# A change to a kernel

A Trainium2 kernel in raw Bass. Each change is traced through the code before it is run; then its result is given, and at the end why.

## The inputs

From the reference program:

~~~python
D_MODEL = 1024
BATCH = 1
SEQ = 256
DEPTH = 1
DEC_BATCH = 8
DEC_SEQ = 1
PAST_LEN = 1024
PAGE_SIZE = 128
CONV_WIDTH = D_MODEL // 4
CONV_K = 3
ATTN_HEAD_DIM = 64
ATTN_HEADS = (D_MODEL - CONV_WIDTH) // ATTN_HEAD_DIM
ATTN_WIDTH = ATTN_HEADS * ATTN_HEAD_DIM
D_MIX = CONV_WIDTH + ATTN_WIDTH
D_IN_PROJ = 3 * CONV_WIDTH + 3 * ATTN_WIDTH
DILATED_PATTERNS = ((128, 1), (512, 4), (2048, 16))
WINDOW_MAX = max(w for w, _ in DILATED_PATTERNS)
ATTN_SCALE = 1.0 / math.sqrt(ATTN_HEAD_DIM)
N_BUCKETS = 32
MAX_DISTANCE = WINDOW_MAX
MEM_TOKENS = 256
MEM_HEADS = 4
MEM_HEAD_DIM = D_MODEL // MEM_HEADS
MEM_WIDTH = MEM_HEADS * MEM_HEAD_DIM
MEM_SCALE = 1.0 / math.sqrt(MEM_HEAD_DIM)
N_EXPERTS = 32
TOP_K = 4
D_FF = D_MODEL
SWIGLU_LIMIT = 7.0
SWIGLU_ALPHA = 1.702
EXPERT_BLOCK = 128
LN_EPS = 1e-5
DEEPNORM_ALPHA = (2 * DEPTH) ** 0.25
DEEPNORM_BETA = (8 * DEPTH) ** -0.25
NEG_INF = -1e30
kernel_name = 'hymba_conv_dilated_attn_moe_decoder_step'
~~~

The reference program's inputs, by name, type and shape:

~~~text
x_prompt: float32 [1, 256, 1024]
x_sample: float32 [8, 1, 1024]
mem_prompt: float32 [1, 256, 1024]
cache_win_k: float32 [1, 8, 1024, 12, 64]
cache_win_v: float32 [1, 8, 1024, 12, 64]
state_conv: float32 [1, 8, 2, 256]
cache_mem_k: float32 [1, 8, 256, 4, 256]
cache_mem_v: float32 [1, 8, 256, 4, 256]
rel_bias_table: float32 [32, 12]
w_in: float32 [1, 1024, 3072]
w_conv: float32 [1, 3, 256]
w_out: float32 [1, 1024, 1024]
ln1_g: float32 [1, 1024]
ln1_b: float32 [1, 1024]
w_mem_q: float32 [1, 1024, 1024]
w_mem_k: float32 [1, 1024, 1024]
w_mem_v: float32 [1, 1024, 1024]
w_mem_o: float32 [1, 1024, 1024]
ln2_g: float32 [1, 1024]
ln2_b: float32 [1, 1024]
w_router: float32 [1, 1024, 32]
b_router: float32 [1, 32]
w_gate_up: float32 [1, 32, 1024, 2048]
b_gate_up: float32 [1, 32, 2048]
w_down: float32 [1, 32, 1024, 1024]
b_down: float32 [1, 32, 1024]
ln3_g: float32 [1, 1024]
ln3_b: float32 [1, 1024]
~~~

## The kernel

This version passes the check below. Parts that the changes do not touch are left out, as marked.

~~~python
import math
from contextlib import ExitStack
import numpy as np
import concourse.bass as bass
from concourse import mybir
F32 = mybir.dt.float32
BF16 = mybir.dt.bfloat16
F32R = mybir.dt.float32r
I32 = mybir.dt.int32
ALU = mybir.AluOpType
ACT = mybir.ActivationFunctionType
AX = mybir.AxisListType
P = 128
D = 1024
DC = D // P
NP_ = 256
NS = 8
T = NP_ + NS
TCH = [(0, P), (P, P), (2 * P, NS)]
# ... lines 20 to 27 left out
NX = 32
TOPK = 4
SLOTS = 64
# ... lines 31 to 55 left out
def constants():
# ... lines 57 to 60 left out
    own = np.zeros((P, NS * H))
# ... lines 62 to 73 left out
    at, off = {}, 0
    for k, v in parts.items():
        at[k] = (off, v.shape[1])
# ... lines 77 to 97 left out
def decoder_layer(nc, x_prompt, x_sample, mem_prompt, cache_win_k, cache_win_v, state_conv, cache_mem_k,
                  cache_mem_v, rel_bias_table, w_in, w_conv, w_out, ln1_g, ln1_b, w_mem_q, w_mem_k, w_mem_v,
                  w_mem_o, ln2_g, ln2_b, w_router, b_router, w_gate_up, b_gate_up, w_down, b_down, ln3_g,
                  ln3_b, const, y_prompt, y_sample, o_wk, o_wv, o_conv, o_mk, o_mv, o_sk, o_sv, o_sconv):
    ctx = ExitStack()
    with ctx:
        def sem(name):
            return ctx.enter_context(nc.semaphore(name))
        ring = ctx.enter_context(nc.sbuf_tensor("ring", [P, RING, 2048], F32))
        LATE = 2 * AW + H * 256 + 2 * D + 2 * 512 + 2 * 512
        ARENA = 28590 - LATE
        arena = ctx.enter_context(nc.sbuf_tensor("arena", [P, ARENA], F32))
        with ExitStack() as early:
            x_split = early.enter_context(nc.sbuf_tensor("x_split", [P, 2, DC, T], F32R))
            w_split = early.enter_context(nc.sbuf_tensor("w_split", [P, 2, 2, 1024], F32R))
        assert 2 * DC * T + 4 * 1024 <= LATE
        late = ctx.enter_context(nc.sbuf_tensor("late", [P, LATE], F32))
        nswi = ctx.enter_context(nc.sbuf_tensor("nswi", [1, 4], I32))
        ps = ctx.enter_context(nc.psum_tensor("ps", [P, 8, 512], F32))
        psf = ps[:, :, :].rearrange("p b n -> p (b n)")
        scratch_bias = nc.dram_tensor("scratch_bias", [H, P, 384], F32, kind="Internal").ap()
        scratch_q = nc.dram_tensor("scratch_q", [NS, AW], F32, kind="Internal").ap()
        scratch_mq = nc.dram_tensor("scratch_mq", [NS, D], F32, kind="Internal").ap()
# ... lines 121 to 126 left out
        def view(a, *dims):
            n = int(np.prod(dims))
            v = arena[:, a:a + n] if a < ARENA else late[:, a - ARENA:a - ARENA + n]
            if len(dims) == 2:
                return v.rearrange("p (a b) -> p a b", a=dims[0])
            if len(dims) == 3:
                return v.rearrange("p (a b c) -> p a b c", a=dims[0], b=dims[1])
            return v
# ... lines 135 to 139 left out
        ident = con("ident")
# ... lines 141 to 143 left out
        def tiny(n):
            a = cut[0]
            cut[0] += n
            assert cut[0] <= 700
            return small[:, a:a + n]
        a_xT = region(DC * T)
        xT = view(a_xT, DC, T)
# ... lines 151 to 157 stand in the diff
        ks_nat = view(a_proj, AW)
        vs_nat = view(a_proj + AW, AW)
        knat = view(a_proj + V0 * T, 2, AW)
        a_mix = region(DC * T)
        mixT = view(a_mix, DC, T)
# ... lines 163 to 165 left out
        memk_nat = view(a_xh, 2, D)
        qs_nat = view(a_xh + 2 * D, D)
# ... lines 168 to 175 left out
        a_memv = region(2 * D)
        memv = view(a_memv, 2, D)
        a_lg = region(2 * 512)
        lg = view(a_lg, 2, 512)
        a_pt = region(2 * 512)
        pt = view(a_pt, 2, 512)
# ... lines 182 to 187 stand in the diff
        selfw = view(a_bias + 264 + 256, 128)
        avs = view(a_bias + 264 + 384, 2, D)
        stT = tiny(2 * 16).rearrange("p (c n) -> p c n", c=2)
        us = tiny(2 * NS).rearrange("p (c b) -> p c b", c=2)
        ul = tiny(2 * 2).rearrange("p (c k) -> p c k", c=2)
        wc = tiny(6).rearrange("p (k c) -> p k c", k=3)
        gcol = [tiny(DC) for _ in range(2)]
        bcol = [tiny(DC) for _ in range(2)]
        mx, nm, sm, rs = (tiny(4).rearrange("p (a b) -> p a b", a=2) for _ in range(4))
        ssm = tiny(8)
        stats = tiny(36).rearrange("p (t n) -> p t n", t=3)
        mv = tiny(6).rearrange("p (t n) -> p t n", t=3)
        rstd = tiny(6).rearrange("p (t n) -> p t n", t=3)
        tab = tiny(H)
        tab8 = tiny(NS * H)
        bsm = tiny(2 * H).rearrange("p (c h) -> p c h", c=2)
        brc = tiny(1)
        bself = tiny(1)
        warm = tiny(2)
        sself = tiny(1)
        dself = tiny(H)
# ... lines 209 to 214 stand in the diff
        u2 = view(m0 + 1536, 512)
        sg_ = view(m0 + 2048, 512)
        act_ = view(m0 + 2560, 512)
        actT = view(m0 + 3072, 4, P)
        yb = view(m0 + 3584, 2, 512)
        wr = view(m0 + 4608, DC, NX)
# ... lines 221 to 230 stand in the diff
        lgTs = view(m2 + 768, T)
        top8 = view(m2 + 768 + T, 3, 8)
        left, rsum = (view(m2 + 792 + T + 3 * i, 3) for i in range(2))
        cmax, over, lim4 = view(m2 + 798 + T, 1), view(m2 + 799 + T, 1), view(m2 + 800 + T, 4)
        assert 804 + T <= 2 * AW
        extra = [view(a, 2048) for a in (a_memT, a_memv, a_lg, a_bias + D)]
        yo = view(a_bias, 3, D)
# ... lines 238 to 249 left out
        s_zero = sem("s_zero")
# ... lines 251 to 254 left out
        s_xhi = sem("s_xhi")
        s_xlo = sem("s_xlo")
        s_whi = sem("s_whi")
# ... lines 258 to 263 stand in the diff
        s_bt = sem("s_bt")
        s_bt_out = sem("s_bt_out")
        s_bscr = sem("s_bscr")
# ... lines 267 to 306 left out
        s_sq = sem("s_sq")
        s_xh = sem("s_xh")
        s_lt = sem("s_lt")
# ... lines 310 to 316 stand in the diff
        s_low = sem("s_low")
        s_nsw = sem("s_nsw")
        s_yo = sem("s_yo")
        s_g3d = sem("s_g3d")
        dve_own = sem("dve_own")
        e_sel = sem("e_sel")
        e_selg = sem("e_selg")
        e_sb = sem("e_sb")
# ... lines 325 to 423 left out
        def _(sp):
            sp.dma_start(ident, const[:, 0:P]).then_inc(s_ident, 16)
            for j in range(2):
# ... lines 427 to 429 left out
                if j == 0:
                    sp.dma_start(xh[0:NS, 2, :], x_sample.rearrange("b s d -> (b s) d")).then_inc(s_ident, 16)
            sp.dma_start(cst[:, P:NCONST], const[:, P:NCONST]).then_inc(s_const, 16)
            sp.dma_start(tab[0:NX, :], rel_bias_table).then_inc(s_const, 16)
            sp.dma_start(xh[0:2 * NS, 0, 0:CW], state_conv[0].rearrange("b k c -> (b k) c")).then_inc(s_const, 16)
# ... lines 435 to 459 left out
            def item_load(e0, m):
                e, i = e0 + m // PER_EXPERT, m % PER_EXPERT
                dst, done = expert_slot(m), expert_landed(m)
                if i < 8:
                    src = gate_rows[bass.ds(e, 1), i * P:(i + 1) * P, :].rearrange("a p n -> (a p) n")
                    sp.dma_start(dst, src).then_inc(done, 16)
                else:
                    src = down_rows[bass.ds(e, 1), (i - 8) * 2 * P:(i - 7) * 2 * P, :].rearrange(
# ... lines 468 to 500 left out
            with sp.Fori(1, NX // 4) as r:
# ... lines 502 to 504 left out
            with sp.If(rounds > NX // 4):
                with sp.Fori(NX // 4, rounds) as r:
# ... lines 507 to 518 left out
            sp.wait_ge(s_stored, 16 * 5)
            sp.wait_ge(s_kvst, 16 * 4)
            sp.wait_ge(s_mst, 16 * 2)
        @block.gpsimd
# ... lines 523 to 531 stand in the diff
                for k in range(3):
                    pool.dma_start(wc[:, k, :], w_conv[0, k].rearrange("(c p) -> p c", p=P)).then_inc(s_par, 16)
                for g, b, gc, bc in ((ln1_g, ln1_b, gcol[0], bcol[0]), (ln2_g, ln2_b, gcol[1], bcol[1])):
# ... lines 535 to 541 stand in the diff
            def spread(kind, src, width, i, done):
                n = AT[(kind, i)]
                reader_done(pool, n - RING)
                dst = ring[:, n % RING, 0:2 * width].rearrange("p (b n) -> p b n", b=2)
                pool.dma_start(dst, src[2 * i:2 * i + 2].unsqueeze(0).broadcast_to((P, 2, width))).then_inc(
                    done, 16)
            def products(kq, kk, width, b):
# ... lines 549 to 552 left out
                nc.gpsimd.tensor_tensor(k, k, q.unsqueeze(1).broadcast_to((P, 2, width)), ALU.mult).then_inc(
# ... lines 554 to 587 left out
            for i in MEM_PAIRS:
                spread("mqb", scratch_mq, D, i, s_mq[i])
            for b in BY_POOL:
                products("mqb", "mk", D, b)
            pool.wait_ge(s_kvst, 64)
            pool.dma_start(wr, w_router[0].rearrange("(c p) e -> p c e", p=P)).then_inc(s_late, 16)
            pool.wait_ge(s_dn, 56)
            pool.dma_start(g3[:, 0, :], ln3_g.broadcast_to((P, D))).then_inc(s_g3, 16)
# ... lines 596 to 601 stand in the diff
            nc.gpsimd.tensor_tensor(y1, y1, g3[:, 0, :], ALU.mult).then_inc(s_y1, 1)
            pool.wait_ge(s_y1, 1)
            nc.gpsimd.tensor_tensor(y1, y1, g3[:, 1, :], ALU.add).then_inc(s_y1, 1)
        @block.scalar
        def _(act):
            for c in range(DC):
                act.wait_ge(s_xT, c + 1)
# ... lines 609 to 614 stand in the diff
            def high_part(p):
                if p >= WPIECES:
                    return
# ... lines 618 to 621 left out
                nc.scalar.copy(w_hi[p % 2], win_piece(p)).then_inc(s_whi, 1)
            high_part(0)
            for g in range(6):
                for p in range(4 * g, 4 * g + 4):
# ... lines 626 to 631 stand in the diff
            def expo(h, wide_):
                act.wait_ge(s_nm, h + 1)
                b = h % 2
                parts = ((0, 256), (256, 512)) if wide_ else ((0, 128), (128, 384))
                for c, (a, z) in enumerate(parts):
# ... lines 637 to 639 left out
            def pt_out(h, n):
# ... lines 641 to 643 left out
                nc.scalar.copy(pt[:, h % 2, 0:n], ps[:, 6, 0:n]).then_inc(s_pt_out, 1)
            def av_out(h):
                act.wait_ge(s_av, h + 1)
                r = E * (h % 2)
                nc.scalar.copy(mixT[r:r + E, 2 + h // 2, 0:NP_], ps[r:r + E, 7, 0:NP_]).then_inc(s_av_out, 1)
# ... lines 649 to 669 left out
            def sample_av_out(k, width):
                for g in range(2):
                    act.wait_ge(s_sav, 2 * k + g + 1)
                    nc.scalar.copy(avs[:, g, 0:width], psf[:, 2048 + 1024 * g:2048 + 1024 * g + width]).then_inc(
                        s_sav_out, 1)
            def layer_norm(k):
                for t, (_, n) in enumerate(TCH):
# ... lines 677 to 679 left out
                    nc.scalar.activation(xh[0:n, t, :], psf[0:n, 512 * ROWB[t]:512 * ROWB[t] + D], ACT.Identity,
                                         bias=mv[0:n, t, 1:2], scale=rstd[0:n, t, 1:2]).then_inc(s_xh, 1)
                for c in range(0, DC, 2):
                    act.wait_ge(s_lt, DC * k + c + 1)
                    nc.scalar.activation(xT[:, c, :], ps[:, 2 + c % 4, 0:T], ACT.Identity, bias=bcol[k][:, c:c + 1],
                                         scale=gcol[k][:, c:c + 1]).then_inc(s_lt_out, 1)
            def last_layer_norm():
                for i, t in enumerate(LORDER):
                    n = TCH[t][1]
                    act.wait_ge(s_var, 6 + i + 1)
                    nc.scalar.activation(rstd[0:n, t, 0:1], rstd[0:n, t, 0:1], ACT.Sqrt).then_inc(s_sq, 1)
                    if i == 0:
                        act.wait_ge(s_mr, 6 + 1)
                        nc.scalar.activation(yo[0:n, t, :], psf[0:n, 512 * LASTB[t]:512 * LASTB[t] + D],
# ... lines 694 to 709 left out
            for n in range(40, 48):
                dense_out(n, mqT[:, n - 40, :], T, 1.0 / 16)
            for h in range(H, H + MH + 2):
# ... lines 713 to 716 left out
                if h >= H + 2:
                    act.wait_ge(s_av, h - 1)
                    j = h - 2 - H
                    nc.scalar.copy(mixT[:, 2 * j:2 * j + 2, 0:NP_],
# ... lines 721 to 724 left out
            sample_av_out(1, D)
            nc.scalar.activation(warm[:, 1:2], con("ones")[:, 0:1], ACT.Sqrt)
            layer_norm(1)
# ... lines 728 to 734 stand in the diff
            act.sem_inc(e_yb, 1)
            act.sem_inc(e_at_out, 1)
            pairs_but_one = act.value_load(nswi[0:1, 3:4], min_val=15, max_val=79)
            act.wait_ge(e_gx, 1)
            nc.scalar.copy(xTe, ps[:, 6:8, :].rearrange("p b (c n) -> p (b c) n", n=P)).then_inc(e_gx_out, 1)
            def pair(it, last=False):
                for a in range(2):
                    act.wait_ge(e_g2, 2 * it + (a + 1))
                    nc.scalar.activation(sg_, g2, ACT.Sigmoid, scale=1.702).then_inc(e_sig, 1)
                    if a == 1 and not last:
                        act.wait_ge(e_gx, it + 2)
                        nc.scalar.copy(xTe, ps[:, 6:8, :].rearrange("p b (c n) -> p (b c) n", n=P)).then_inc(
                            e_gx_out, 1)
                    act.wait_ge(e_at, 2 * it + (a + 2))
                    nc.scalar.copy(actT, ps[:, 2, :].rearrange("p (q n) -> p q n", q=4)).then_inc(e_at_out, 1)
                act.wait_ge(e_dn, 2 * it + 2)
                if last:
                    nc.scalar.copy(yb[:, 0, :], ps[:, 4, :]).then_inc(e_yb, 1)
                else:
                    nc.scalar.copy(yb, ps[:, 4:6, :]).then_inc(e_yb, 1)
# ... lines 755 to 759 left out
        def _(dve):
            own = [0]
            def link(ins):
                own[0] += 1
                ins.then_inc(dve_own, 1)
                dve.wait_ge(dve_own, own[0])
            dve.wait_ge(s_const, 48)
            def low_parts(p0, p1):
                for p in range(p0, p1):
                    if p % 2 == 0:
                        arrived(dve, ("win", p // 2))
                    dve.wait_ge(s_whi, p + 1)
                    if p >= 2:
                        piece_used(dve, p - 2)
                    nc.vector.tensor_tensor(w_lo[p % 2], win_piece(p), w_hi[p % 2].bitcast(F32),
                                            ALU.subtract).then_inc(s_wlo, 1)
            for c in range(DC):
                dve.wait_ge(s_xhi, c + 1)
                nc.vector.tensor_tensor(x_lo[c], xT[:, c, :], x_hi[c].bitcast(F32), ALU.subtract).then_inc(s_xlo, 1)
# ... lines 779 to 784 stand in the diff
            nc.vector.tensor_copy(bsm, ps[:, 5, 0:2 * H].rearrange("p (c h) -> p c h", c=2)).then_inc(s_bt_out, 1)
            nc.vector.tensor_copy(bself[0:NS * H, :], ps[0:NS * H, 5, 32:33]).then_inc(s_bt_out, 1)
            nc.vector.tensor_copy(stT, ps[:, 6, 0:32].rearrange("p (c n) -> p c n", c=2)).then_inc(s_bt_out, 1)
            def rows_out(k, dst, n, width):
# ... lines 789 to 795 stand in the diff
            dve.wait_ge(s_par, 16 * 8)
            dve.wait_ge(s_bt_out, 4)
            u = proj[:, GC0:GC0 + 2, :]
            link(nc.vector.tensor_tensor(u, u, proj[:, HH0:HH0 + 2, :], ALU.mult))
            nc.vector.tensor_copy(us, u[:, :, NP_:T]).then_inc(s_conv, 1)
            nc.vector.tensor_copy(ul, u[:, :, NP_ - 2:NP_]).then_inc(s_conv, 1)
            link(nc.vector.tensor_scalar(mixT[:, 0, :], u[:, 0, :], wc[:, 2, 0:1], None, ALU.mult))
            low_parts(18, 19)
            link(nc.vector.tensor_scalar(mixT[:, 1, :], u[:, 1, :], wc[:, 2, 1:2], None, ALU.mult))
            for tap, back in ((1, 1), (0, 2)):
                for c in range(2):
                    o = mixT[:, c, back:NP_]
                    link(nc.vector.scalar_tensor_tensor(o, u[:, c, 0:NP_ - back], wc[:, tap, c:c + 1], o,
                                                        ALU.mult, ALU.add))
                    o = mixT[:, c, NP_:T]
                    st = stT[:, c, :].rearrange("p (b k) -> p k b", k=2)[:, tap, :]
                    link(nc.vector.scalar_tensor_tensor(o, st, wc[:, tap, c:c + 1], o, ALU.mult, ALU.add))
                low_parts(20 - tap, 21 - tap)
            link(nc.vector.tensor_tensor(mixT[:, 0:2, :], mixT[:, 0:2, :], proj[:, GB0:GB0 + 2, :], ALU.mult))
            low_parts(21, WPIECES)
            nc.vector.tensor_copy(beforeb, con("before")).then_inc(s_low, 1)
# ... lines 817 to 826 left out
            link(nc.vector.tensor_tensor(q_s, q_s, ks_nat[0:NS, :], ALU.mult))
            nc.vector.tensor_reduce(dself[0:NS, :], q_s.rearrange("p (h e) -> p h e", h=H), AX.X, ALU.add).then_inc(
                s_selfd, 1)
            def head_max(h):
# ... lines 831 to 836 left out
                for c, (a, z, w) in enumerate(((0, 128, 128), (128, 384, 0))):
                    nc.vector.tensor_tensor_reduce(lg[:, b, a:z], ps[:, 4 + b, a:z], bias[:, h, w:256], 1.0, -3e38,
                                                   ALU.add, ALU.max, mx[:, b, c:c + 1]).then_inc(dve_own, 1)
                    own[0] += 1
                dve.wait_ge(dve_own, own[0])
                nc.vector.tensor_scalar(nm[:, b, :], mx[:, b, :], -1.0, None, ALU.mult).then_inc(s_nm, 1)
            def head_norm(h, parts):
                b = h % 2
                dve.wait_ge(s_ex, 2 * h + 2)
                link(nc.vector.reciprocal(rs[:, b, :], sm[:, b, :]))
                for c, (a, z) in enumerate(parts):
                    ins = nc.vector.tensor_scalar(lg[:, b, a:z], lg[:, b, a:z], rs[:, b, c:c + 1], None, ALU.mult)
                    ins.then_inc(s_pn, 1)
            def key_sums(kk, width, heads, b, n_products, done):
# ... lines 851 to 854 left out
                nc.vector.tensor_reduce(dst, src, AX.X, ALU.add).then_inc(done, 1)
# ... lines 856 to 898 left out
                    nc.vector.tensor_tensor(selfw[0:NS, 0:n], ps[0:NS, 6, 0:n], con("own")[0:NS, :],
                                            ALU.mult).then_inc(s_spT_out, 1)
# ... lines 901 to 916 left out
            def residual(n0):
                for n in range(n0, n0 + DC):
                    dve.wait_ge(s_dn, n + 1)
                    x = xT[:, n - n0, :]
                    nc.vector.scalar_tensor_tensor(x, x, ALPHA, ps[:, n % 4, 0:T], ALU.mult, ALU.add).then_inc(
                        s_dn_out, 1)
            def stats_of(k, i, t, bank, between=lambda: None):
                n = TCH[t][1]
                dve.wait_ge(s_ln, 3 * k + i + 1)
                for j in range(2):
                    own[0] += 1
                    nc.vector.bn_stats(stats[0:n, t, 6 * j:6 * j + 6], ps[0:n, bank + j, :]).then_inc(dve_own, 1)
                    if j == 0:
                        between()
                dve.wait_ge(dve_own, own[0])
                link(nc.vector.bn_aggr(mv[0:n, t, :], stats[0:n, t, :]))
                nc.vector.tensor_scalar(rstd[0:n, t, 0:1], mv[0:n, t, 1:2], EPS, None, ALU.add).then_inc(s_var, 1)
# ... lines 934 to 940 left out
            def layer_norm(k):
# ... lines 942 to 945 left out
                for c in range(1, DC, 2):
                    dve.wait_ge(s_lt, DC * k + c + 1)
                    nc.vector.tensor_scalar(xT[:, c, :], ps[:, 2 + c % 4, 0:T], gcol[k][:, c:c + 1],
                                            bcol[k][:, c:c + 1], ALU.mult, ALU.add).then_inc(s_lt_odd, 1)
            def last_layer_norm():
                dve.wait_ge(s_g3, 32)
                for i, t in enumerate(LORDER):
                    n = TCH[t][1]
                    stats_of(2, i, t, LASTB[t])
                    if i:
                        nc.vector.scalar_tensor_tensor(
                            yo[0:n, t, :], psf[0:n, 512 * LASTB[t]:512 * LASTB[t] + D], mv[0:n, t, 0:1],
                            g3[0:n, 0, :], ALU.subtract, ALU.mult).then_inc(s_g3d, 1)
                    scale_of(2, i, t, i == 0)
                    if i:
                        dve.wait_ge(s_g3d, i)
                        nc.vector.scalar_tensor_tensor(yo[0:n, t, :], yo[0:n, t, :], rstd[0:n, t, 1:2],
                                                       g3[0:n, 1, :], ALU.mult, ALU.add).then_inc(s_yo, 1)
            dve.wait_ge(s_kr, NS)
            sc4 = ssc[:, 0:2 * NS * H].rearrange("p (c b h) -> p c b h", c=2, b=NS)
            for c in range(2):
                nc.vector.tensor_tensor(sc4[:, c], sc4[:, c], bsm[:, c, :].unsqueeze(1).broadcast_to((P, NS, H)),
                                        ALU.add).then_inc(s_ss, 1)
# ... lines 969 to 972 left out
            rows_out(7, qs_nat[0:NS, :], NS, D)
            def mem_head_max(h):
                b = h % 2
                dve.wait_ge(s_sc, h + 1)
                link(nc.vector.tensor_reduce(mx[:, b, :], ps[:, 4 + b, :].rearrange("p (c m) -> p c m", c=2), AX.X,
# ... lines 978 to 990 left out
            for b in BY_POOL:
                if b not in BY_ACT:
                    key_sums("mk", D, MH, b, NS + BY_POOL.index(b) + 1, s_kr2)
# ... lines 994 to 998 left out
            for tl in (lgt, posm, gat, SelT, yb):
                ins = nc.vector.memset(tl, 0.0)
                if tl is not yb:
                    own[0] += 1
                    ins.then_inc(dve_own, 1)
            ins.then_inc(s_yz, 1)
            dve.wait_ge(dve_own, own[0])
            dve.wait_ge(s_rt, 1)
            nc.vector.tensor_scalar(lgTs[0:NX, :], ps[0:NX, 0, 0:T], brc[0:NX, :], None, ALU.add).then_inc(
                s_rt_out, 1)
            dve.wait_ge(s_rt, 2)
            own[0] += 2
            nc.vector.tensor_copy(lgt[:, 0:2, :], ps[:, 1, 0:2 * NX].rearrange("p (t e) -> p t e", t=2)).then_inc(
                dve_own, 1)
            nc.vector.tensor_copy(lgt[0:NS, 2, :], ps[0:NS, 1, 2 * NX:3 * NX]).then_inc(dve_own, 1)
            dve.wait_ge(dve_own, own[0])
            for t in range(3):
                own[0] += 1
                nc.vector.max(top8[:, t, :], lgt[:, t, :]).then_inc(dve_own, 1)
            dve.wait_ge(dve_own, own[0])
            wide = lambda v: v.broadcast_to((P, 3, NX))
            own[0] += 2
            nc.vector.tensor_tensor(gtm, lgt, wide(top8[:, :, 3:4]), ALU.is_gt).then_inc(dve_own, 1)
            nc.vector.tensor_tensor(eqm, lgt, wide(top8[:, :, 3:4]), ALU.is_equal).then_inc(dve_own, 1)
            dve.wait_ge(dve_own, own[0])
            link(nc.vector.tensor_reduce(left, gtm, AX.X, ALU.add))
            for t in range(3):
                own[0] += 1
                nc.vector.tensor_tensor_scan(cum[:, t, :], con("ones")[:, 0:NX], eqm[:, t, :], left[:, t:t + 1],
                                             ALU.mult, ALU.add).then_inc(dve_own, 1)
            dve.wait_ge(dve_own, own[0])
# ... lines 1030 to 1035 stand in the diff
            nc.vector.scalar_tensor_tensor(posm[:, 0:2, :], ps[:, 1, 128:192].rearrange("p (t e) -> p t e", t=2),
                                           1.0, msk[:, 0:2, :], ALU.add, ALU.mult).then_inc(dve_own, 1)
# ... lines 1038 to 1051 stand in the diff
                                        ALU.mult).then_inc(e_selg, 1)
# ... lines 1053 to 1058 stand in the diff
            for i, (per, at0) in enumerate(((16.0, 16.0), (8.0, 8.0), (8.0, 7.0), (16.0, 15.0))):
# ... lines 1060 to 1065 stand in the diff
            link(nc.vector.reciprocal(rsum, rsum))
            nc.vector.tensor_tensor(gat, rex, wide(rsum.unsqueeze(2)), ALU.mult).then_inc(s_rt_out, 1)
            dve.wait_ge(s_rt_out, 4)
# ... lines 1069 to 1072 left out
            for half in range(2):
                nc.vector.tensor_copy(SelT[0:NX, half, :], ps[0:NX, 3, 0:T]).then_inc(s_rt_out, 1)
# ... lines 1075 to 1079 left out
            def swiglu(k):
                dve.wait_ge(e_u2, k + 2)
                nc.vector.scalar_tensor_tensor(u2, u2, 1.0, g2, ALU.add, ALU.mult).then_inc(e_mul, 1)
# ... lines 1083 to 1086 left out
            def add_scattered(n):
                dve.wait_ge(e_y_out, DC * n + 1)
                for c in range(DC):
                    dve.wait_ge(e_y, DC * n + (c + 1))
                    nc.vector.tensor_tensor(xT[:, c, :], xT[:, c, :], ps[:, 2 + c % 2, 0:T], ALU.add).then_inc(
# ... lines 1092 to 1096 left out
            with dve.Fori(0, pairs) as it:
# ... lines 1098 to 1101 left out
                nc.vector.tensor_copy(SelT[:, 0, :], ps[:, 3, 0:T]).then_inc(e_st_out, 1)
                nc.vector.tensor_copy(SelT[0:64, 1, :], ps[64:P, 3, 0:T]).then_inc(e_st_out, 1)
                nc.vector.tensor_copy(SelT[64:P, 1, :], ps[0:64, 3, 0:T]).then_inc(e_st_out, 1)
# ... lines 1105 to 1116 left out
        def _(pe):
            mm = nc.tensor.matmul
# ... lines 1119 to 1121 left out
            for c in range(DC):
# ... lines 1123 to 1127 left out
                tp(ps[:, c % 4, 0:P], x2[:, 0, cols], ident)
                tp(ps[:, c % 4, P:2 * P], x2[:, 1, cols], ident)
                tp(ps[:, c % 4, NP_:T], xh[0:NS, 2, cols], ident[0:NS, 0:NS]).then_inc(s_xT, 1)
            arrived(pe, ("mp", 0))
            m2_ = halves(("mp", 0))
            for c in range(DC):
                if c >= 4:
                    pe.wait_ge(s_mT_out, c - 3)
                tp(ps[:, 4 + c % 4, 0:P], m2_[:, 0, P * c:P * c + P], ident)
# ... lines 1137 to 1143 stand in the diff
            for c in range(2):
                mm(ps[:, 5, c * H:(c + 1) * H], oh[:, 384 + c * P:384 + (c + 1) * P], tb, start=True, stop=True)
            mm(ps[0:NS * H, 5, 32:33], tab8[0:NX + 1, :], oh[:, 640:641], start=True, stop=True)
            for c in range(2):
                ins = tp(ps[:, 6, 16 * c:16 * c + 16], xh[0:2 * NS, 0, P * c:P * c + P], ident[0:2 * NS, 0:2 * NS])
            ins.then_inc(s_bt, 1)
            def stay_awake(n, out):
                for _ in range(n):
                    mm(out, ident, ident, start=True, stop=True)
            def dense_half(what, i, tiles):
# ... lines 1154 to 1157 left out
                for j in range(count):
# ... lines 1159 to 1162 left out
                    for k in range(4):
                        kk = 4 * (i % 2) + k
                        ins = mm(out(n), lhs(w, k, kk), rhs(w, k, kk), start=(kk == 0), stop=(kk == 7))
# ... lines 1166 to 1169 left out
            def columns(x):
                return [(lambda n: ps[:, n % 4, 0:T],
# ... lines 1172 to 1177 left out
            def win_half(i):
                for p in (2 * i, 2 * i + 1):
                    pe.wait_ge(s_wlo, p + 1)
                    for j in range(4):
# ... lines 1182 to 1184 left out
                        for k in range(2):
# ... lines 1186 to 1188 left out
                            for m, (w, x) in enumerate(terms):
                                ins = mm(ps[:, n % 4, 0:T], w[p % 2][:, cols], x[kk],
# ... lines 1191 to 1215 left out
            def scores(h):
# ... lines 1217 to 1222 left out
                mm(ps[:, b, P:3 * P], q[:, P:2 * P], k[:, 0:2 * P], start=True, stop=True).then_inc(s_sc, 1)
# ... lines 1224 to 1337 left out
            for h in range(H, H + MH + 2):
                j = h - H
                if j < MH:
# ... lines 1341 to 1344 left out
                    for qc in range(2):
                        for ec in range(2):
                            ins = mm(ps[:, 4 + h % 2, MT * qc:MT * qc + MT], mqT[:, 2 * j + ec, P * qc:P * qc + P],
                                     memkT[:, 2 * j + ec, :], start=(ec == 0), stop=(ec == 1))
                    ins.then_inc(s_sc, 1)
                if 1 <= j <= MH:
                    pe.wait_ge(s_pn, 2 * h)
                    pe.wait_ge(s_pt_out, h - 1)
                    for qc in range(2):
                        for mc in range(2):
                            ins = tp(ps[:, 6, MT * mc + P * qc:MT * mc + P * qc + P],
                                     lg[:, (h - 1) % 2, MT * qc + P * mc:MT * qc + P * mc + P], ident)
                    ins.then_inc(s_pt, 1)
                if j >= 2:
                    pe.wait_ge(s_pt_out, h - 1)
                    pe.wait_ge(s_av_out, h - 2)
                    for ec in range(2):
                        c0 = MT * (j - 2) + P * ec
                        for mc in range(2):
                            ins = mm(ps[:, 7, NP_ * ec:NP_ * ec + NP_], memv[:, mc, c0:c0 + P],
                                     pt[:, h % 2, MT * mc:MT * mc + MT], start=(mc == 0), stop=(mc == 1))
                    ins.then_inc(s_av, 1)
            sample_attention(1, MH, "mv", D)
# ... lines 1368 to 1372 left out
            for c in range(DC):
                ins = mm(ps[0:NX, 0, 0:T], wr[:, c, :], xT[:, c, :], start=(c == 0), stop=(c == 7))
            ins.then_inc(s_rt, 1)
            def x2_rows(t):
                (t0, n), b = TCH[t], (4, 6, 2)[t]
                for c in range(DC):
                    ins = tp(psf[0:n, 512 * b + P * c:512 * b + P * c + P], xT[:, c, t0:t0 + n], ident)
# ... lines 1380 to 1382 left out
            for t, (t0, n) in enumerate(TCH):
                ins = tp(ps[0:n, 1, NX * t:NX * t + NX], lgTs[0:NX, t0:t0 + n], ident[0:NX, 0:NX])
# ... lines 1385 to 1390 left out
            for t, (t0, n) in enumerate(TCH):
                for c in range(t + 1):
                    m = TCH[c][1]
                    w = (beforeb if c == t else onesb)[0:m, 0:n]
                    mm(ps[0:n, 1, 128 + NX * t:128 + NX * t + NX], w, msk[0:m, c, :], start=(c == 0), stop=(c == t))
            for c in range(3):
                m = TCH[c][1]
                ins = mm(ps[0:1, 1, 224:256], onesb[0:m, 0:1], msk[0:m, c, :], start=(c == 0), stop=(c == 2))
# ... lines 1399 to 1409 stand in the diff
            for t, (t0, n) in enumerate(TCH):
                ins = tp(ps[0:NX, 3, t0:t0 + n], gat[0:n, t, :], ident[0:n, 0:n])
            ins.then_inc(s_rt, 1)
            pe.wait_ge(s_nsw, 4)
            def gate_up(r, k):
                a = k % 2
                for c in range(-1, 8):
                    if c >= 0:
# ... lines 1418 to 1424 stand in the diff
                                     w[:, D * gu + 512 * j:D * gu + 512 * j + 512], start=(c < 0), stop=(c == 7),
                                     skip_group_check=True)
# ... lines 1427 to 1429 left out
            def turn_act():
                for q in range(4):
                    ins = tp(ps[:, 2, P * q:P * q + P], act_[:, P * q:P * q + P], ident)
                ins.then_inc(e_at, 1)
            def down(r, k):
                for i in range(4):
                    item_arrived(pe, r, PER_EXPERT * k + 8 + i)
                    w = expert_slot(PER_EXPERT * k + 8 + i).rearrange("p (k n) -> p k n", k=2)
                    for kk in range(2):
                        m = 2 * i + kk
                        x = actT[:, m % 4, 64 * (m // 4):64 * (m // 4) + 64]
                        for j in range(2):
                            half = j if k % 2 == 0 else 1 - j
                            ins = mm(ps[64 * j:64 * j + 64, 4 + half, :], x, w[:, kk, 512 * half:512 * half + 512],
                                     start=(m == 0), stop=(m == 7), skip_group_check=True)
                    ins.then_inc(e_du if i < 3 else e_dn, 1)
            def scatter():
                for c in range(DC):
# ... lines 1448 to 1450 left out
                    mm(ps[:, 2 + c % 2, 0:T], yb[:, half, P * (c % 4):P * (c % 4) + P], SelT[:, half, :],
                       start=True, stop=True).then_inc(e_y, 1)
            scattered = [0]
# ... lines 1454 to 1460 stand in the diff
                    a = 512 * LASTB[t] + P * c
                    mm(psf[0:n, a:a + P], xT[:, c, t0:t0 + n], ident, start=(c % 4 == 0), stop=False,
                       skip_group_check=True)
            def pair(r, j, last=False):
# ... lines 1465 to 1467 left out
                pe.wait_ge(e_sb, it + 1)
# ... lines 1469 to 1479 left out
                for t, (t0, n) in enumerate(TCH):
                    ins = tp(ps[:, 3, t0:t0 + n], SelG[0:n, t].rearrange("p a s -> p (a s)"), ident[0:n, 0:n])
# ... lines 1482 to 1513 left out
            for t in LORDER:
                t0, n = TCH[t]
                for half in range(2):
                    ins = mm(ps[0:n, LASTB[t] + half, :], SelT[:, half, t0:t0 + n], yb[:, half, :], start=False,
# ... lines 1518 to 1543 left out
~~~

## The check

Each version is built for the chip and then run in the instruction-level simulator with its race detector on. The run must end, and the outputs must be finite and agree with the reference within bounds. A version can fail by a data race, a semaphore race, a deadlock, NaN or inf, wrong values, a read of memory that it has not written, or a refusal by the build. The simulator fills memory that was never written with NaN and refuses most reads of bytes that still belong to an earlier tile.

## Change 1, to the kernel above

~~~diff
--- before.py
+++ after.py
@@ -151,7 +151,8 @@
         a_xh = region(3 * D)
         xh = view(a_xh, 3, D)
         a_bgu = region(2 * D)
-        bgu = view(a_bgu, 2 * D)
+        bgu3 = view(a_bgu, D).bitcast(BF16)
+        xs3 = view(a_bgu + D, D // 2).bitcast(BF16)
         a_proj = region(24 * T)
         proj = view(a_proj, 24, T)
         mqT = view(a_proj + Q0 * T, DC, T)
@@ -182,6 +183,7 @@
         assert top[0] == ARENA + LATE
         x_hi, x_lo = ([x_split[:, i, c, :] for c in range(DC)] for i in range(2))
         w_hi, w_lo = ([w_split[:, b, i, :] for b in range(2)] for i in range(2))
+        bgu_f = view(a_mix, 2 * D)
         b_row = view(a_xh + D, 384)
         es = view(a_bias, 264)
         pts = view(a_bias + 264, 2, 128)
@@ -209,6 +211,7 @@
         a_low = a_small + cut[0]
         tiny(P)
         beforeb, onesb = (arena[:, a_low + 64 * i:a_low + 64 * i + 64].bitcast(BF16) for i in range(2))
+        one3 = tiny(NX)
         m0 = a_proj
         xTe = view(m0, DC, P)
         g2 = view(m0 + 1024, 512)
@@ -221,10 +224,14 @@
         g3 = view(m0 + 4864, 2, D)
         m1 = m0 + 4864 + 2 * D
         assert m1 + 768 + 2 * T + 2 * SLOTS <= a_mix + DC * T
-        Sel = view(m1, 3, 2, SLOTS)
+        Sel = view(m1, 3 * SLOTS).bitcast(BF16).rearrange("p (t a s) -> p t a s", t=3, a=2)
         SelG = view(m1 + 384, 3, 2, SLOTS)
         SelT = view(m1 + 768, 2, T)
-        selE = view(m1 + 768 + 2 * T, 2, SLOTS)
+        selE = view(m1 + 768 + 2 * T, SLOTS).bitcast(BF16).rearrange("p (a s) -> p a s", a=2)
+        x3 = view(a_xh, 3 * D).bitcast(BF16).rearrange("p (t k n) -> p t k n", t=2, k=3)
+        rest = view(m0 + 1024, 2, D)
+        rest_s = view(m0, D)
+        mid_s = view(a_bgu + D + D // 2, D // 2).bitcast(BF16)
         m2 = a_vnat
         lgt, gtm, eqm, cum, posm, gat, rex = (view(m2 + 96 * i, 3, NX) for i in (0, 1, 2, 3, 5, 6, 7))
         msk = view(m2 + 384, 48).bitcast(BF16).rearrange("p (t e) -> p t e", t=3)
@@ -258,6 +265,9 @@
         s_wlo = sem("s_wlo")
         s_wused = sem("s_wused")
         s_bgu = sem("s_bgu")
+        s_bcut = sem("s_bcut")
+        s_brest = sem("s_brest")
+        s_bgu3 = sem("s_bgu3")
         s_half = sem("s_half")
         s_dn = sem("s_dn")
         s_dn_out = sem("s_dn_out")
@@ -310,7 +320,11 @@
         s_lt_out = sem("s_lt_out")
         s_lt_odd = sem("s_lt_odd")
         s_x2 = sem("s_x2")
-        s_x2_out = sem("s_x2_out")
+        s_x1 = sem("s_x1")
+        s_xr = sem("s_xr")
+        s_x2b = sem("s_x2b")
+        s_x3 = sem("s_x3")
+        s_xz = sem("s_xz")
         s_rt = sem("s_rt")
         s_rt_out = sem("s_rt_out")
         s_gex = sem("s_gex")
@@ -523,9 +537,9 @@
         def _(pool):
             nc.gpsimd.memset(tab[NX:NX + 1, :], 1.0).then_inc(s_zero, 1)
             pool.wait_ge(s_zero, 1)
-            nc.gpsimd.memset(bgu, 0.0).then_inc(s_zero, 1)
+            nc.gpsimd.memset(xs3, 0.0).then_inc(s_xz, 1)
+            pool.wait_ge(s_xz, 1)
             pool.wait_ge(s_const, 48)
-            pool.wait_ge(s_zero, 2)
             nc.gpsimd.tensor_copy(tab8[0:NX + 1, :].rearrange("p (b h) -> p b h", b=NS),
                                   tab[0:NX + 1, :].unsqueeze(1).broadcast_to((NX + 1, NS, H))).then_inc(s_zero, 1)
             with nc.allow_non_contiguous_dma(reason="columns of small parameters"):
@@ -535,7 +549,8 @@
                     pool.dma_start(gc, g[0].rearrange("(c p) -> p c", p=P)).then_inc(s_par, 16)
                     pool.dma_start(bc, b[0].rearrange("(c p) -> p c", p=P)).then_inc(s_par, 16)
                 pool.dma_start(brc[0:NX, :], b_router[0].rearrange("(e a) -> e a", a=1)).then_inc(s_par, 16)
-            pool.dma_start(bgu[0:NX, :], b_gate_up[0]).then_inc(s_bgu, 16)
+            for i in range(3):
+                pool.dma_start(bgu_f[NX * i:NX * i + NX, :], b_gate_up[0]).then_inc(s_bgu, 16)
             pool.dma_start(o_sconv[0, :, 0, :], state_conv[0, :, 1, :]).then_inc(s_stored, 16)
             pool.wait_ge(s_bt_out, 1)
             pool.dma_start(scratch_bias, b_row[0:H, :].unsqueeze(1).broadcast_to((H, P, 384))).then_inc(s_bscr, 16)
@@ -596,6 +611,9 @@
             pool.dma_start(g3[:, 1, :], ln3_b.broadcast_to((P, D))).then_inc(s_g3, 16)
             pool.wait_ge(s_yz, 1)
             pool.dma_start(yb[0:NX], b_down[0].rearrange("e (h n) -> e h n", h=2)).then_inc(s_first, 16)
+            for t in range(2):
+                pool.wait_ge(s_x2b, t + 1)
+                nc.gpsimd.tensor_tensor(x3[:, t, 2, :], rest[:, t, :], x3[:, t, 1, :], ALU.subtract).then_inc(s_x3, 1)
             y1 = yo[:, LORDER[0], :]
             pool.wait_ge(s_g3, 32)
             pool.wait_ge(s_xh, 7)
@@ -609,6 +627,8 @@
                 nc.scalar.copy(xT[:, c, :], ps[:, c % 4, 0:T]).then_inc(s_xT_out, 1)
                 act.wait_ge(s_xT_out, c + 1)
                 nc.scalar.copy(x_hi[c], xT[:, c, :]).then_inc(s_xhi, 1)
+            act.wait_ge(s_bgu, 48)
+            nc.scalar.copy(bgu3[0:2 * NX, :], bgu_f[0:2 * NX, :]).then_inc(s_bcut, 1)
             def dense_out(n, dst, width, scale=1.0):
                 act.wait_ge(s_dn, n + 1)
                 nc.scalar.activation(dst, ps[:, n % 4, 0:width], ACT.Copy, scale=scale).then_inc(s_dn_out, 1)
@@ -626,6 +646,12 @@
                     high_part(p + 1)
                 for n in range(4 * g, 4 * g + 4):
                     dense_out(n, proj[:, n, :], T, 0.125 if Q0 <= n < K0 else 1.0)
+                if g == 0:
+                    act.wait_ge(s_brest, 1)
+                    nc.scalar.copy(bgu3[0:NX, :], bgu_f[0:NX, :]).then_inc(s_bcut, 1)
+                if g == 1:
+                    act.wait_ge(s_brest, 2)
+                    nc.scalar.copy(bgu3[0:3 * NX, :], bgu_f[0:3 * NX, :]).then_inc(s_bgu3, 1)
             act.wait_ge(s_bscr, 16)
             act.dma_start(bias, bass.AP(scratch_bias.tensor, P - 1, [[383, P], [P * 384, H], [1, 256]])).then_inc(
                 s_bias, 16)
@@ -728,7 +754,14 @@
             for t, (_, n) in enumerate(TCH):
                 act.wait_ge(s_x2, t + 1)
                 b = (4, 6, 2)[t]
-                nc.scalar.copy(xh[0:n, t, :], psf[0:n, 512 * b:512 * b + D]).then_inc(s_x2_out, 1)
+                if t == 0:
+                    act.wait_ge(s_xz, 1)
+                nc.scalar.copy(x3[:, t, 0, :] if t < 2 else xs3[0:n, :], psf[0:n, 512 * b:512 * b + D]).then_inc(
+                    s_x1, 1)
+            for t, (_, n) in enumerate(TCH):
+                act.wait_ge(s_xr, t + 1)
+                nc.scalar.copy(x3[:, t, 1, :] if t < 2 else mid_s[0:n, :],
+                               rest[:, t, :] if t < 2 else rest_s[0:n, :]).then_inc(s_x2b, 1)
             act.wait_ge(s_rt_out, 3)
             nc.scalar.activation(rex, rex, ACT.Exp).then_inc(s_gex, 1)
             act.wait_ge(s_nsw, 4)
@@ -779,6 +812,9 @@
             for c in range(DC):
                 dve.wait_ge(s_mT, c + 1)
                 nc.vector.tensor_copy(memT[:, c, :], ps[:, 4 + c % 4, 0:MT]).then_inc(s_mT_out, 1)
+            dve.wait_ge(s_bcut, 1)
+            nc.vector.tensor_tensor(bgu_f[0:2 * NX, :], bgu_f[0:2 * NX, :], bgu3[0:2 * NX, :],
+                                    ALU.subtract).then_inc(s_brest, 1)
             low_parts(0, 2)
             dve.wait_ge(s_bt, 1)
             nc.vector.tensor_copy(b_row[0:H, :], ps[0:H, 4, 0:384]).then_inc(s_bt_out, 1)
@@ -789,7 +825,15 @@
                 b = (4, 4, 6, 4, 6, 4, 6)[k] if k < 7 else 4
                 dve.wait_ge(s_nat, k + 1)
                 nc.vector.tensor_copy(dst, psf[0:n, 512 * b:512 * b + width]).then_inc(s_nat_out, 1)
-            low_parts(2, 16)
+            low_parts(2, 6)
+            dve.wait_ge(s_bcut, 2)
+            nc.vector.tensor_tensor(bgu_f[0:NX, :], bgu_f[0:NX, :], bgu3[0:NX, :],
+                                    ALU.subtract).then_inc(s_brest, 1)
+            link(nc.vector.tensor_tensor(one3[0:3 * NX, :], ident[0:3 * NX, 0:NX], ident[0:3 * NX, NX:2 * NX],
+                                         ALU.add))
+            link(nc.vector.tensor_tensor(one3[0:3 * NX, :], one3[0:3 * NX, :], ident[0:3 * NX, 2 * NX:3 * NX],
+                                         ALU.add))
+            low_parts(6, 16)
             rows_out(0, qs_nat[0:NS, 0:AW], NS, AW)
             low_parts(16, 18)
             dve.wait_ge(s_dn_out, 6)
@@ -1030,6 +1074,13 @@
             link(nc.vector.scalar_tensor_tensor(cum, cum, float(TOPK), eqm, ALU.is_le, ALU.mult))
             nc.vector.tensor_tensor(msk, cum, gtm, ALU.add).then_inc(s_rt_out, 1)
             nc.vector.tensor_tensor(rex, lgt, wide(top8[:, :, 0:1]), ALU.subtract).then_inc(s_rt_out, 1)
+            def rest_of(t):
+                n = TCH[t][1]
+                b = (4, 6, 2)[t]
+                dve.wait_ge(s_x1, t + 1)
+                nc.vector.tensor_tensor(rest[:, t, :] if t < 2 else rest_s[0:n, :], psf[0:n, 512 * b:512 * b + D],
+                                        x3[:, t, 0, :] if t < 2 else xs3[0:n, :], ALU.subtract).then_inc(s_xr, 1)
+            rest_of(0)
             dve.wait_ge(s_rt_out, 2)
             dve.wait_ge(s_rt, 3)
             own[0] += 2
@@ -1038,14 +1089,18 @@
             nc.vector.scalar_tensor_tensor(posm[0:NS, 2:3, :], ps[0:NS, 1, 192:224].unsqueeze(1), 1.0,
                                            msk[0:NS, 2:3, :], ALU.add, ALU.mult).then_inc(dve_own, 1)
             dve.wait_ge(dve_own, own[0])
+            for k in (1, 2):
+                own[0] += 1
+                nc.vector.tensor_copy(posm[32 * k:32 * k + NS, 2, :], posm[0:NS, 2, :]).then_inc(dve_own, 1)
+            dve.wait_ge(dve_own, own[0])
             four = (P, 3, 2, SLOTS)
             iota4 = con("iota").rearrange("p (a s) -> p a s", a=2).unsqueeze(1).broadcast_to(four)
             def select(q):
                 nc.vector.tensor_tensor(Sel, iota4, posm[:, :, bass.ds(q, 2)].unsqueeze(3).broadcast_to(four),
                                         ALU.is_equal).then_inc(e_sel, 1)
             def pick_biases(q):
-                nc.vector.tensor_copy(selE, ident[:, bass.ds(q, 2)].unsqueeze(2).broadcast_to((P, 2, SLOTS))
-                                      ).then_inc(e_sb, 1)
+                nc.vector.tensor_copy(selE[0:3 * NX], one3[0:3 * NX, bass.ds(q, 2)].unsqueeze(2).broadcast_to(
+                    (3 * NX, 2, SLOTS))).then_inc(e_sb, 1)
             def advance(q, n):
                 dve.wait_ge(e_sel, n)
                 nc.vector.tensor_tensor(SelG, Sel, gat[:, :, bass.ds(q, 2)].unsqueeze(3).broadcast_to(four),
@@ -1053,6 +1108,8 @@
                 nc.vector.tensor_scalar(posm[:, :, bass.ds(q, 2)], posm[:, :, bass.ds(q, 2)], -float(SLOTS), None,
                                         ALU.add).then_inc(e_pos, 1)
             select(0)
+            rest_of(1)
+            rest_of(2)
             link(nc.vector.tensor_reduce(cmax[0:1, :], ps[0:1, 1, 224:256], AX.X, ALU.max))
             link(nc.vector.tensor_scalar(lim4[0:1, :], con("limit")[0:1, :], cmax[0:1, :], None, ALU.is_lt))
             link(nc.vector.tensor_reduce(over[0:1, :], lim4[0:1, :], AX.X, ALU.add))
@@ -1060,6 +1117,10 @@
                 nc.vector.tensor_scalar(nswi[0:1, i:i + 1], over[0:1, :], per, at0, ALU.mult, ALU.add).then_inc(
                     s_nsw, 1)
             pick_biases(0)
+            dve.wait_ge(s_x2b, 3)
+            nc.vector.tensor_copy(xs3[32:32 + NS, :], mid_s[0:NS, :]).then_inc(s_x3, 1)
+            nc.vector.tensor_tensor(xs3[64:64 + NS, :], rest_s[0:NS, :], mid_s[0:NS, :], ALU.subtract).then_inc(
+                s_x3, 1)
             dve.wait_ge(s_gex, 1)
             link(nc.vector.tensor_tensor(rex, rex, msk, ALU.mult))
             link(nc.vector.tensor_reduce(rsum, rex, AX.X, ALU.add))
@@ -1137,7 +1198,7 @@
                 tp(ps[:, 4 + c % 4, P:2 * P], m2_[:, 1, P * c:P * c + P], ident).then_inc(s_mT, 1)
             pe.wait_ge(s_mT_out, DC)
             pe.wait_ge(s_const, 48)
-            pe.wait_ge(s_zero, 3)
+            pe.wait_ge(s_zero, 2)
             oh = con("oh")[0:NX + 1, :]
             tb = tab[0:NX + 1, :]
             mm(ps[0:H, 4, 0:384], tb, oh[:, 0:384], start=True, stop=True)
@@ -1399,11 +1460,16 @@
             ins.then_inc(s_rt, 1)
             def gather():
                 for c in range(DC):
-                    for t, (_, n) in enumerate(TCH):
-                        ins = mm(ps[:, 6 + c // 4, P * (c % 4):P * (c % 4) + P], xh[0:n, t, P * c:P * c + P],
-                                 Sel[0:n, t].rearrange("p a s -> p (a s)"), start=(t == 0), stop=(t == 2))
+                    out = ps[:, 6 + c // 4, P * (c % 4):P * (c % 4) + P]
+                    for t in range(2):
+                        for k in range(3):
+                            mm(out, x3[:, t, k, P * c:P * c + P], Sel[:, t].rearrange("p a s -> p (a s)"),
+                               start=(t == 0 and k == 0), stop=False)
+                    ins = mm(out, xs3[0:64 + NS, P * c:P * c + P], Sel[0:64 + NS, 2].rearrange("p a s -> p (a s)"),
+                             start=False, stop=True)
                 ins.then_inc(e_gx, 1)
-            pe.wait_ge(s_x2_out, 3)
+            pe.wait_ge(s_xr, 3)
+            pe.wait_ge(s_x3, 4)
             pe.wait_ge(e_sel, 1)
             gather()
             pe.wait_ge(s_rt_out, 4)
@@ -1418,7 +1484,7 @@
                         item_arrived(pe, r, PER_EXPERT * k + c)
                         w, x = expert_slot(PER_EXPERT * k + c), xTe[:, c, SLOTS * a:SLOTS * a + SLOTS]
                     else:
-                        w, x = bgu, selE[:, a, :]
+                        w, x = bgu3[0:3 * NX, :], selE[0:3 * NX, a, :]
                     for gu in range(2):
                         for j in range(2):
                             ins = mm(ps[64 * j:64 * j + 64, gu, :], x,
@@ -1454,7 +1520,7 @@
             pe.sem_inc(e_at, 1)
             pairs = pe.value_load(nswi[0:1, 0:1], min_val=16, max_val=80)
             last_round = pe.value_load(nswi[0:1, 2:3], min_val=7, max_val=39)
-            pe.wait_ge(s_bgu, 16)
+            pe.wait_ge(s_bgu3, 1)
             def sum_turned(t, half):
                 t0, n = TCH[t]
                 for c in range(4 * half, 4 * half + 4):
~~~

### Trace

1. Hunks in order.
- Views: `bgu` becomes `bgu3` (bf16, 2048 wide) and `xs3` (bf16, 1024 wide) in a_bgu. `bgu_f` lies on a_mix. `one3 = tiny(NX)` is new. `Sel` and `selE` become bf16. `x3` lies on a_xh, `rest` and `rest_s` on m0, `mid_s` in a_bgu.
- Semaphores: s_bcut, s_brest, s_bgu3, s_x1, s_xr, s_x2b, s_x3 and s_xz are added; s_x2_out goes.
- Pool: zeroes `xs3`, makes three bias loads, and computes `x3[:, t, 2, :]`.
- Scalar: cuts the biases three times, then copies the high and middle parts of x.
- Vector: bias remainders, `one3`, `rest_of`, posm copies, `pick_biases` on 96 rows, sample rows of `xs3`.
- Tensor: s_zero 3 becomes 2; `gather` has seven matmuls per column block; the bias matmul is bf16 with K=96; the last bias wait is on s_bgu3.

2. Sizes. a_bgu has 2048 words: bgu3 0..1023, xs3 1024..1535, mid_s 1536..2047. x3 needs 2·3·1024 bf16 = 3072 words, exactly 3·D. Sel needs 384 bf16 = 192 words. selE needs 128 bf16 = 64 words. bgu_f needs 2048 words in a_mix, which has 8·264 = 2112. The printed `tiny` calls up to dself add up to 311, the 128 of `tiny(P)` gives 439, and one3 gives 471 against 700. Further `tiny` calls in left-out lines cannot be counted.

3. Bias arithmetic. Rows 0..95 of bgu_f hold three copies of b. Cut 1 stores bf16(b) in bgu3 rows 0..63, and Vector leaves r1 in bgu_f rows 0..63. Cut 2 stores bf16(r1) in rows 0..31, and Vector leaves r2 there. The last copy, `bgu3[0:3 * NX, :]`, gives low, middle and high parts in the three row groups. `one3[p, e]` is 1 where p mod 32 = e, so `selE` picks all three rows of an expert. The sum is b to about 24 bits. Rows 96..127 are never read.

4. Does the bias chain deadlock? Pool loads after s_const, with no wait on Scalar, and s_bgu reaches 48 = 3·16, the full count. Scalar gives s_bcut 1 before `high_part(0)`. Vector waits for it after the memT copies, then gives s_brest 1 before `low_parts(0, 2)`. At g=0 Scalar needs s_brest 1 only, then gives s_bcut 2. Vector's `low_parts(2, 6)` needs s_whi 6, which is `high_part(5)` at p=4, the first trip of g=1, after that copy. At g=1 Scalar waits for s_brest 2 after p=4..7; `high_part(8)` and column 7 need pieces 6 and 7 lowered, and these come from `low_parts(6, 16)`, which waits on nothing Scalar does after s_bgu3. No cycle forms.

5. Is bgu_f still read when the convolution writes `mixT[:, 0, :]`? `dve.wait_ge(s_dn_out, 6)` alone is too weak, because the copy follows column 7. `low_parts(16, 18)` comes earlier on Vector and waits for s_whi 18, from `high_part(17)` at p=16, g=4. That Scalar instruction is queued far behind the g=1 copy, and the Trainium skill's PSUM page calls that queue strict FIFO. The write is behind the read.

6. s_zero: tab memset 1, tab8 copy 2. The printed tensor wait is 2. The xs3 memset now counts on s_xz. `tab8` follows `pool.wait_ge(s_zero, 1)` and s_const. Whether a left-out line waits for s_zero 3 or s_x2_out cannot be seen.

7. Splitting x. Scalar copies PSUM to `x3[:, 0, 0, :]` after s_x2 1, and x3 overlays xh and spreads over neighbouring tiles. Are tensor reads of xh finished? The router matmul reads all of xT and precedes `x2_rows`, so the transposes of xh are finished. Then `rest_of(0)` waits for s_x1 1 and reads banks 4 and 5 while Scalar moves to 6 and 7. `rest_of(1)` and `rest_of(2)` wait for 2 and 3. Each bank passes from Scalar to Vector with a wait, so no two-engine bank conflict arises.

8. Is anything alive under rest (m0+1024..3071) or rest_s (m0..1023)? ks_nat and vs_nat sit at m0..1535. Pool issues the wr load only after `pool.wait_ge(s_kvst, 64)`, and the router matmul reads wr; its wait is in a left-out line. `x2_rows` and s_x1 follow it, so the stores that s_kvst counts are finished. yb starts at m0+3584 and is clear. xTe is rewritten only after e_gx 1, and g2, u2 and later views only after the gather, which waits for s_x3 4.

9. Counts for the gather. s_xr gets 3 from Vector. s_x2b gets 3 from Scalar. s_x3 gets 2 from Pool and 2 from Vector; the wait is for all 4, so which arrives first does not matter. Pool reads rest[t] and the middle part after s_x2b t+1, which implies s_xr t+1. Vector reads its own rest_s after `dve.wait_ge(s_x2b, 3)`, which passes through Scalar and so closes the same-engine read-after-write.

10. Deadlock on the new route? `rest_of(0)` stands before Vector's wait for s_rt 3. Tensor's `x2_rows` calls must lie in the left-out lines before the position matmuls, since the lines from there to the old gather wait are printed without one. Waits in those lines could use s_rt_out values up to 3, all given before `rest_of(0)`. The three s_x2 increments can therefore come first. Scalar then needs `s_xz` 1, given at the head of the Pool block, and s_xr, and its Exp comes afterwards, with s_gex waited for later on Vector. Pool's new `s_x2b` waits precede only its `x3[:, t, 2, :]` subtractions and the final y1 work.

11. Sample rows. xs3 rows 0..71 are the operand: 0..7 high, 32..39 middle, 64..71 low, zeros elsewhere from the memset, so no NaN. Sel[0:72, 2] comes from posm: rows 0..7 copied to 32.. and 64.. after a dve_own wait, another wait before `select`, other rows zero. `advance` subtracts 64 from all rows alike, so the copies stay equal in later rounds. SelG is transposed with `SelG[0:n, t]`, n=8, so the copies add nothing twice. Start partitions 0, 32 and 64 are quadrant starts, and both inputs of the low subtraction start at 0.

12. Gather matmuls. For c=0, t=0, k=0 has start, five more accumulate, and xs3 stops. The next block's start clears bank 6's written bits, but block 0 is already complete and its data stay. c=7 ends in bank 7 and gives e_gx. Both operands are bf16 in each product; the bias product also has both bf16, accumulating in fp32 with the fp32 expert products. `psf` minus x3 has one PSUM input on Vector, and Pool touches SBUF only. High, middle and low parts rebuild x nearly exactly.

13. `one3` is 32 wide, while the old source was 128 wide. Could q reach 32? The loop that forms q is left out; `select` already indexes posm, also 32 wide, so the same q range suits both if they are called alike. one3 is built with two `link` calls, and ident has landed because Vector already consumed s_mT products that used it.

14. Weighing. No printed line gives a fault. The riskiest new access is bgu_f over mixT, closed by s_whi 18 inside `low_parts(16, 18)`; next is rest over the old projections, closed by s_kvst 64 through wr. The remaining doubt lies in left-out lines: the `tiny` total, q, and old semaphore counts. The forecast is a pass.

Verdict before the run: it passes the check (chance of passing: 80 in 100).

### Result

The version passed the check. It also gave the right result on a Trainium2 chip.

## Why change 1 passed

A near version failed with a data race:

~~~text
RaceCondition: Serialization hazard (Pool instruction with Q7 core 0 writing SBUF partitions 32-47 then Pool instruction with Q7 core 2 writing SBUF partitions 32-47): the earlier instruction is Pool instruction #5 and engine Pool is only synchronized with Pool instructions through #4 when the current instruction issues; two Q7 cores both reading, or both writing, the same 16 SBUF partitions at the same time can corrupt data and hang the Pool engine (seen on trn2 hardware). Make the Pool engine wait for the earlier instruction's completion before it issues the current one.
Earlier instruction:
[cut]
~~~

From that version to this one:

~~~diff
--- before.py
+++ after.py
@@ -537,6 +537,7 @@
         def _(pool):
             nc.gpsimd.memset(tab[NX:NX + 1, :], 1.0).then_inc(s_zero, 1)
+            pool.wait_ge(s_zero, 1)
             nc.gpsimd.memset(xs3, 0.0).then_inc(s_xz, 1)
-            pool.wait_ge(s_zero, 1)
+            pool.wait_ge(s_xz, 1)
             pool.wait_ge(s_const, 48)
             nc.gpsimd.tensor_copy(tab8[0:NX + 1, :].rearrange("p (b h) -> p b h", b=NS),
~~~

The most fragile spot is the head of the Pool block. `nc.gpsimd.memset(tab[NX:NX + 1, :], 1.0)` starts at partition 32. Q7 cores are counted from an operand's start partition, so core 0 writes that row, in the group 32-47. `nc.gpsimd.memset(xs3, 0.0)` starts at partition 0, so core 2 writes 32-47. The bytes differ, but two cores would write the same 16 partitions.

Here `pool.wait_ge(s_zero, 1)` stands between the two memsets. The near version had that wait after the second one, and its message names exactly core 0 then core 2 on partitions 32-47, with Pool synchronized only through #4. That #5 is the `tab` memset is likely, since the message's instruction text is cut. The rule comes from the message; the Trainium skill's GPSIMD page adds that consecutive Pool instructions are no barrier between cores. `pool.wait_ge(s_xz, 1)` then orders the `xs3` memset before the `tab8` copy. That copy also starts at partition 0, so its cores match the memset's, and the message does not show that this second wait was needed.

The other new overlays hold by waits: `low_parts(16, 18)` keeps the convolution behind the bias cuts over `mixT`, and the gather waits for `s_xr` 3 and `s_x3` 4.

The trace in hindsight. The forecast was right, but no step tested the two Pool memsets against each other. Step 6 only noted that "The xs3 memset now counts on s_xz", and step 14 named other accesses as riskiest. The near run shows that the wait between the memsets mattered.

Step 4 is false where it says `low_parts(6, 16)` "waits on nothing Scalar does after s_bgu3". Its last trip, p=15, waits for `s_whi` 16, from `high_part(15)` at p=14 in g=3, after the `s_bgu3` copy. No cycle follows, because Vector gives `s_brest` 2 before that call.

Steps 2, 6, 8, 10 and 13 leaned on left-out lines: the `tiny` total, old semaphore counts, the wait before the router matmul, the place of `x2_rows`, and the range of q. The pass settles these for this build and input.

To carry over. When a change retargets a Pool memset next to another Pool instruction, map each operand's 16-partition groups to Q7 cores from its own start partition, and check that a completion wait or an explicit drain separates any two instructions in which different cores both read, or both write, one group, even where the bytes differ.
